# A change to a kernel

A Trainium2 kernel in raw Bass for eight cores. Each change is traced through the code before it is run; then its result is given, and at the end why.

## The inputs

From the reference program:

~~~python
D_MODEL = 1024
BATCH = 1
SEQ = 512
DEPTH = 2
N_MIXERS = 2
HEAD_DIM = 64
N_HEADS = D_MODEL // HEAD_DIM
DILATED_GROUPS = ((128, 1), (512, 4), (2048, 16))
N_GROUPS = len(DILATED_GROUPS)
ROPE_THETA = 500000.0
ROPE_DIM = HEAD_DIM // 4
BLK = 64
CONV_WIDTH = 3
FFN_HIDDEN = -(-8 * D_MODEL // (3 * 256)) * 256
NORM_EPS = 1e-6
NEG_INF = -1e30
kernel_name = "hybrid_dilated_attn_shortconv_adaln_encoder"
_drawn_inputs = setup_inputs
def setup_inputs(seed: int = 0) -> dict:
    key = jax.random.key(seed)
    ks = jax.random.split(key, 16)
    D, F = D_MODEL, FFN_HIDDEN
    n_a = (DEPTH + N_MIXERS - 1) // N_MIXERS
    n_b = DEPTH // N_MIXERS
    nrm = lambda k, shape, fan: jax.random.normal(k, shape, jnp.float32) * (fan ** -0.5)
    return {
        "x": jax.random.normal(ks[0], (BATCH, SEQ, D), jnp.float32),
        "c": jax.random.normal(ks[1], (BATCH, D), jnp.float32),
        "attn_w_qkv": nrm(ks[2], (n_a, D, N_GROUPS * 3 * D), D),
        "attn_w_o": nrm(ks[3], (n_a, D, D), D),
        "conv_w_in": nrm(ks[4], (n_b, D, 3 * D), D),
        "conv_w": nrm(ks[5], (n_b, CONV_WIDTH, D), CONV_WIDTH),
        "conv_w_out": nrm(ks[6], (n_b, D, D), D),
        "ada_w": nrm(ks[7], (DEPTH, D, 6 * D), D),
        "ada_b": 0.02 * jax.random.normal(ks[8], (DEPTH, 6 * D), jnp.float32),
        "norm_mix_g": 1.0 + 0.02 * jax.random.normal(ks[9], (DEPTH, D), jnp.float32),
        "norm_ffn_g": 1.0 + 0.02 * jax.random.normal(ks[10], (DEPTH, D), jnp.float32),
        "ffn_w_in": nrm(ks[11], (DEPTH, D, 2 * F), D),
        "ffn_w_out": nrm(ks[12], (DEPTH, F, D), F),
        "final_g": 1.0 + 0.02 * jax.random.normal(ks[13], (D,), jnp.float32),
    }
def setup_inputs(seed=0):
    import zlib
    import numpy as np
    out = dict(_drawn_inputs(seed))
    spreads = {}
    factors = {'norm_ffn_g': 2.885, 'norm_mix_g': 3.16, 'final_g': 2.779}
    for name, (base, spread) in spreads.items():
        noise = np.random.default_rng([zlib.crc32(name.encode()), seed]).standard_normal(out[name].shape)
        drawn = base * np.exp(spread * noise) if base else spread * noise
        out[name] = __import__('jax').numpy.asarray(drawn.astype(out[name].dtype))
    for name, factor in factors.items():
        out[name] = (out[name] * factor).astype(out[name].dtype)
    return out
~~~

## The kernel

This version passes the check below. Parts that the changes do not touch are left out, as marked.

~~~python
from contextlib import ExitStack
import numpy as np
import concourse.bass as bass
from concourse import mybir
F32 = mybir.dt.float32
F32R = mybir.dt.float32r
ALU = mybir.AluOpType
ACT = mybir.ActivationFunctionType
AXIS = mybir.AxisListType
P = 128
CORES = 8
D = 1024
S = 512
KT = D // P
F = 2816
FT = F // P
DH = 64
HEADS = D // DH
GROUPS = 3
EPS = 1e-6
SCALE = DH ** -0.5
NEG = -1e30
OWN = S // CORES
T = OWN + 2
REACH = 64
W0 = T + 2 * REACH
KEYS = 2 * S + W0
GROUP_ORDER = (1, 2, 0)
KCOL = {1: 0, 2: S, 0: 2 * S}
KLEN = {1: S, 2: S, 0: W0}
VTILE = {1: 0, 2: 4, 0: 8}
VTILES = 10
DILATION = (1, 4, 16)
QUARTERS = 4
QF = D // QUARTERS
SLAB = KT * QF
HALF = D // 2
# ... lines 38 to 49 stand in the diff
KEY_TILES = tuple(("K", g, pair) for g in (1, 0, 2) for pair in (0, 1))
TILES = (("V", 1, (0, 1)), ("V", 1, (2, 3)), ("Q", 1, 0), ("V", 2, (0, 1)), ("V", 2, (2, 3)), ("Q", 2, 0), ("Q", 0, 0),
# ... lines 52 to 56 left out
SLABS_Q = len(SLAB_ORDER)
QKV_SLABS = QUARTERS * SLABS_Q
SLAB_ORDERS = (SLAB_ORDER,) * (QUARTERS - 1) + (SLAB_ORDER_LAST,)
ALL_TILES = TILES * (QUARTERS - 1) + TILES_LAST
QKV_TILES = len(ALL_TILES)
LAST_START = (QUARTERS - 1) * NT
WO = QKV_SLABS
PAIRS = FT // 2
# ... lines 65 to 70 left out
SLABS = FFN_OUT1 + PAIRS
# ... lines 72 to 76 left out
FILL_BANKS = 3
HT_BANK = (3, 6)
DOWN_BANK = 4
NORM_BANK = 6
# ... lines 81 to 112 stand in the diff
    what, g, _ = ALL_TILES[j]
    return quarter(j) * SLABS_Q + SLAB_ORDERS[quarter(j)].index((what[0], g))
# ... lines 115 to 120 left out
def buffers(first, order, more=None):
# ... lines 122 to 124 left out
    slots, before, uses, last, count = [], [], [], {}, {}
# ... lines 126 to 134 left out
        last[slot] = n
        count[slot] = count.get(slot, 0) + 1
# ... lines 137 to 140 left out
HI_SLOT, HI_BEFORE, _ = buffers(HI1, range(HI1 + HI2))
def chunk_buffers():
    slots, before, uses, last, count = [], [], [], {}, {}
    for c in range(JOBS * KT):
        slot = c % (ARING + 2 * len(HEAD_SLOTS)) if c < HEAD_CHUNKS else (c - HEAD_CHUNKS) % ARING
        slots.append(slot)
        before.append(last.get(slot))
        last[slot] = c
        count[slot] = count.get(slot, 0) + 1
# ... lines 150 to 168 stand in the diff
HEAD_AT = ((NT, NT + 2, NT + 3), (NT + 2, NT + 4, NT + 5), (NT + 4, NT + 6, NT + 7), (NT + 6, NT + 8, NT + 9))
HEAD_AT_3RD = ((NT, NT + 2, NT + 3), (NT + 2, NT + 4, NT + 5), (NT + 4, NT + 6, NT + 8), (NT + 6, NT + 8, NT + 9))
HEAD_AT_LAST = ((12, 14, 17), (14, 16, 17), (15, 17, 18), (16, 18, 19))
def head_slots():
    at = {"S": {}, "T": {}, "V": {}}
    for q, heads in enumerate((HEAD_AT,) * (QUARTERS - 2) + (HEAD_AT_3RD, HEAD_AT_LAST)):
        for i in range(4):
            for name, slot in zip("STV", heads[i]):
                at[name].setdefault(q * NT + slot, []).append(4 * q + i)
    return at
AT = head_slots()
# ... lines 180 to 186 stand in the diff
            j = max(j, last_tile(HI_BEFORE[n]))
# ... lines 188 to 204 stand in the diff
            t = nc.alloc_sbuf_tensor_at(name, shape, dt, offset=at[0])
            at[0] += (4 * int(np.prod(shape[1:])) + 63) // 64 * 64
            return t
        def sem(name):
            return ctx.enter_context(nc.semaphore(name))
# ... lines 210 to 218 left out
        v_at = at[0]
        V = sb("values", [P, 2, VTILES, QF])
        prob_at = at[0]
# ... lines 222 to 233 stand in the diff
        cosT = sb("cos", [P, S])
# ... lines 235 to 237 left out
        ropeB = sb("rope_b", [P, S])
# ... lines 239 to 254 stand in the diff
        std = sb("rms", [T, 1])
# ... lines 256 to 260 left out
        rden = sb("denom_inv", [P, 2])
# ... lines 262 to 276 stand in the diff
            wlo2.append(sb(f"w_lo_more{i}", [P, SLAB], F32R))
        at[0] = k_at
        xall = sb("x_all", [P, KT, S])
        at[0] = v_at
        sqall = sb("squares_all", [P, KT, S])
        at[0] = prob_at
        stdall = sb("rms_all", [P, 2, S])
        ones = sb("ones", [P, P])
        assert at[0] <= ada_at
        at[0] = h_at
# ... lines 287 to 291 left out
        at[0] = k_at
# ... lines 293 to 298 left out
        at[0] = v_at + 4 * VTILES * QF
# ... lines 300 to 304 left out
        at[0] = ctok_at = v_at + 4 * (VTILES * QF + SLAB)
# ... lines 306 to 308 left out
        at[0] = ctok_at
        gu_low = sb("gate_up_low", [T, HALF])
        at[0] = prob_at + 4 * SLAB
# ... lines 312 to 316 left out
        at[0] = ada_at
        Sb2 = sb("probs_last", [P, KEYS])
        ps = ctx.enter_context(nc.psum_tensor("ps", [P, 8, 512], F32))
        flat = ps[:, :, :].rearrange("p b n -> p (b n)")
        raw_in = [sem(f"raw_in{i}") for i in range(RING + RING_MORE)]
        ada_in = [sem(f"ada_in{i}") for i in range(ARING + 2 * len(HEAD_SLOTS))]
        x_in = [sem(f"x_in{i}") for i in range(4)]
        xown_in = sem("xown_in")
        small_in = sem("small_in")
        tables_in = sem("tables_in")
# ... lines 327 to 355 stand in the diff
        qk_ready = sem("qk_ready")
# ... lines 357 to 365 left out
        o_ready = sem("o_ready")
# ... lines 367 to 415 left out
        counts = {s_: 0 for s_ in ("x", "hid", "both", "cu", "b")}
        sems = {"x": x_read, "hid": hidtok_ready, "both": both_ready, "cu": cu_ready, "b": b_ready}
        fill_read = []
        for slabs in FILLS:
# ... lines 420 to 431 left out
            fill_read.append((sems[what], counts[what]))
        def hi(n, cols):
            i = HI_SLOT[n]
            return whi1[:, i, cols] if i < HI1 else whi2[:, i - HI1, cols]
        def lo(n, cols):
            i = RAW_SLOT[n]
            return wlo1[:, i, cols] if i < RING else wlo2[i - RING][:, cols]
# ... lines 439 to 453 stand in the diff
            i = ADA_SLOT[c]
            if i < ARING:
                return aring[:, i, :]
            slot, a = divmod(i - ARING, 2)
            return raw1[:, HEAD_SLOTS[slot], a * D:a * D + D]
# ... lines 459 to 464 left out
        def cols_of(i):
            return slice(HALF * i, HALF * i + HALF)
        ALL = slice(0, SLAB)
        WIDE, NARROW = slice(0, T), slice(0, OWN)
        block = ctx.enter_context(nc.Block())
        @block.sync
        def _(sp):
            def load_slab(n):
                slot = RAW_SLOT[n]
# ... lines 474 to 485 stand in the diff
                    sp.wait_ge(pv_done, HEADS)
                elif slot == RING + 4:
                    sp.wait_ge(pv_done, HEADS - 4)
                elif slot == RING + 5:
                    sp.wait_ge(tile_done, last_tile(FFN_IN1 - 1))
# ... lines 491 to 502 stand in the diff
                load_chunk(c)
            load_slab(0)
            load_slab(1)
            for dst, src in ((cosT, rope[0]), (sinT, rope[1]), (mask, masks), (idn, ident), (cw, convw), (edge, edges)):
                sp.dma_start(dst[:, :], src).then_inc(tables_in, 16)
            c = 0
            for n in range(2, SLABS):
# ... lines 510 to 513 left out
                if RAW_BEFORE[n] == QKV_SLABS - 1:
                    sp.dma_start(x[:, :], xown).then_inc(xown_in, 16)
            for i in range(2):
# ... lines 517 to 560 stand in the diff
            def highs(upto):
                for n in range(highs_done[0], min(upto + 1, SLABS)):
                    if HI_BEFORE[n] is not None:
                        act.wait_ge(tile_done, last_tile(HI_BEFORE[n]))
                    elif n >= HI1:
                        act.wait_ge(tile_done, QKV_TILES)
                    act.wait_ge(raw_in[RAW_SLOT[n]], 16 * RAW_USE[n])
                    if n < SLABS - 1:
                        nc.scalar.copy(hi(n, ALL), raw(n, ALL)).then_inc(hi_ready, 1)
                    else:
# ... lines 571 to 577 stand in the diff
                nc.scalar.activation(sqall[:, k, :], xall[:, k, :], ACT.Square).then_inc(sqall_ready, 1)
            act.wait_ge(setup, 1)
            act.wait_ge(ssqall_ready, 1)
            nc.scalar.activation(stdall[:, 0, :], ps[:, NORM_BANK, :], ACT.Sqrt, bias=eps[:, 0:1],
                                 scale=1.0 / D).then_inc(stdall_ready, 1)
            act.wait_ge(gain_ready, 1)
            for k in range(KT):
# ... lines 585 to 592 stand in the diff
            highs(1)
# ... lines 594 to 605 left out
            def take_o(hd):
                act.wait_ge(pv_done, hd + 1)
                pair = hd // 2
                nc.scalar.copy(a_in[:, pair, 0:T], ps[:, OBANK, pair % 2 * T:pair % 2 * T + T]).then_inc(o_hi, 1)
            def take_spread(v, i, bank):
                act.wait_ge(spread_done, 2 * v + i + 1)
                nc.scalar.copy(gate_rows(v, WIDE, cols_of(i)), ps[WIDE, bank, :]).then_inc(gb_ready, 1)
            def high_rotated(j, count):
                what, g, part = ALL_TILES[j]
                act.wait_ge(rotated, count)
                for hd in (0, 1):
                    if what == "QT":
                        src = ropeA[half(hd), 0:2 * GROUPS * T].rearrange("p (a n) -> p a n", a=2 * GROUPS)
                        for i in (hd, 1 - hd):
                            nc.scalar.copy(q_hi[half(i), hd, :, :], src).then_inc(qk_hi, 1)
# ... lines 621 to 633 stand in the diff
                    take_pt(hd)
                for hd in AT["S"].get(j, ()):
                    probs(hd)
                for hd in AT["V"].get(j, ()):
                    if hd % 2:
# ... lines 639 to 649 stand in the diff
                if j >= QKV_TILES:
                    continue
                what, g, part = ALL_TILES[j]
                e = quarter(j) % 2
# ... lines 654 to 662 stand in the diff
                        act.wait_ge(qk_ready, QK_QUARTER * quarter(j))
                    i = GROUP_ORDER.index(g)
                    nc.scalar.copy(qtok[:, i, :], ps[WIDE, j % 2, 0:QF]).then_inc(q_copied, 1)
                if what == "V":
                    act.wait_ge(tile_done, j + 1)
                    n = len(part)
                    src = ps[:, j % 2, 0:n * QF].rearrange("p (a n) -> p a n", a=n)
                    v0 = VTILE[g] + part[0]
                    if g:
                        nc.scalar.copy(V[:, e, v0:v0 + n, :], src).then_inc(v_ready, 1)
                    else:
                        nc.scalar.copy(V[:, e, v0, :], src[:, 0, :]).then_inc(v_ready, 1)
                        nc.scalar.copy(V[0:W0 - P, e, v0 + 1, :], src[0:W0 - P, 1, :]).then_inc(v_ready, 1)
# ... lines 676 to 687 left out
            def norm(i, rows, next_slab, table):
# ... lines 689 to 693 left out
                nc.scalar.activation(std[rows, :], ssq[rows, 2:3], ACT.Sqrt, bias=eps[rows, 0:1],
                                     scale=1.0 / D).then_inc(std_ready, 1)
# ... lines 696 to 744 left out
            def take_cu(i):
# ... lines 746 to 748 left out
                src = ps[:, HT_BANK[i % 2], 0:2 * T].rearrange("p (a n) -> p a n", a=2)
# ... lines 750 to 754 left out
            for i in range(QUARTERS):
# ... lines 756 to 760 left out
                nc.scalar.copy(ctok[:, :], ps[WIDE, FILL_OF[n] % FILL_BANKS, 0:QF]).then_inc(c_ready, 1)
# ... lines 762 to 766 left out
                nc.scalar.copy(btok[NARROW, :], ps[NARROW, FILL_OF[n + 2] % FILL_BANKS, 0:QF]).then_inc(b_ready, 1)
# ... lines 768 to 774 left out
            for i in range(2):
                take_low(6 + i, SLABS - 1, DOWN_BANK + i)
# ... lines 777 to 783 stand in the diff
                dve.wait_ge(link_dve, links[0])
            def lows(upto):
                for n in range(lows_done[0], min(upto + 1, SLABS)):
                    lows_done[0] = n + 1
# ... lines 788 to 852 stand in the diff
                                               in1=hh[:, k, :].bitcast(F32), op0=ALU.add,
                                               op1=ALU.subtract).then_inc(hlo_dve, 1)
# ... lines 855 to 858 left out
            def rotate(j, count):
# ... lines 860 to 862 left out
                src, a, b = ps[:, j % 2, 0:n], ropeA[:, 0:n], ropeB[:, 0:n]
# ... lines 864 to 869 left out
                nc.vector.stream_shuffle(b, src, swap).then_inc(qk_read, 1)
# ... lines 871 to 873 left out
                dve.wait_ge(rotated, count)
            def low_rotated(j, highs):
                what, g, part = ALL_TILES[j]
                for hd in (0, 1):
                    own, other = half(hd), half(1 - hd)
                    if what == "QT":
                        dve.wait_ge(qk_hi, highs + 2 * hd + 2)
                        src = ropeA[own, 0:2 * GROUPS * T].rearrange("p (a n) -> p a n", a=2 * GROUPS)
                        ins = nc.vector.tensor_tensor(q_lo[own, hd, :, :], src, q_hi[own, hd, :, :].bitcast(F32),
                                                      ALU.subtract)
                    else:
                        dve.wait_ge(qk_hi, highs + hd + 1)
                        cols = slice(KCOL[g], KCOL[g] + KLEN[g])
                        ins = nc.vector.tensor_tensor(K[other, part, hd, cols], ropeA[own, 0:KLEN[g]],
                                                      K[own, part, hd, cols].bitcast(F32), ALU.subtract)
                    ins.then_inc(qk_ready, 1)
            def masked(hd):
# ... lines 891 to 898 stand in the diff
                    dve.wait_ge(pt_done, hd)
# ... lines 900 to 903 left out
            def normalise(hd):
# ... lines 905 to 907 left out
                nc.vector.tensor_scalar(probs_at(hd)[WIDE, :], probs_at(hd)[WIDE, :], rden[WIDE, b:b + 1], None,
                                        ALU.mult).then_inc(prob_ready, 1)
            def low_o(hd):
                pair = hd // 2
# ... lines 912 to 923 stand in the diff
                for hd in AT["S"].get(j, ()):
                    masked(hd)
                    for i in chunks[:1]:
                        chunk(HEAD_CHUNKS + i)
                    chunks = chunks[1:]
                    normalise(hd)
# ... lines 930 to 950 stand in the diff
                    if len(halves) == 2 and i == 0:
# ... lines 952 to 955 left out
                    src = ps[rows, banks[i], :]
                    g = gate_rows(v, rows, cols_of(i))
                    if rows is NARROW:
                        dve.wait_ge(low_ready, r + i - 3)
                        nc.vector.tensor_tensor(a, src, low_rows[rows, cols_of(i)], ALU.add).then_inc(x_read, 1)
                        dve.wait_ge(x_read, r + i + 1)
                        link(nc.vector.tensor_tensor(a, a, g, ALU.mult))
                    else:
                        nc.vector.tensor_tensor(a, src, g, ALU.mult).then_inc(x_read, 1)
                        dve.wait_ge(x_read, r + i + 1)
                    xh = x[rows, cols_of(i)]
                    nc.vector.tensor_tensor(xh, xh, a, ALU.add).then_inc(x_upd, 1)
# ... lines 968 to 1063 left out
            for i in range(QUARTERS):
# ... lines 1065 to 1070 left out
                nc.vector.scalar_tensor_tensor(out=cutok[:, :], in0=ctok[:, :], scalar=edge[:, 0:1],
                                               in1=ps[WIDE, FILL_OF[n] % FILL_BANKS, QF:2 * QF],
                                               op0=ALU.mult, op1=ALU.mult).then_inc(cu_ready, 1)
# ... lines 1074 to 1083 left out
            ffn(1, FFN_IN1, FFN_OUT1, NARROW)
            residual(6, SLABS - 1, (DOWN_BANK, DOWN_BANK + 1), NARROW, 3, (0, 1))
# ... lines 1086 to 1120 stand in the diff
                if hd:
                    pe.wait_ge(s_read, hd)
                for i, g in enumerate(GROUP_ORDER):
                    out_ = ps[WIDE, SBANK + i, 0:KLEN[g]]
# ... lines 1125 to 1128 left out
            def transpose(hd):
                pe.wait_ge(prob_ready, hd + 1)
                if hd:
                    pe.wait_ge(pt_ready, hd)
                for i in range(VTILES):
                    n = min(P, KEYS - i * P)
                    a = i % PT_PER_BANK * T
                    last = nc.tensor.transpose(ps[0:n, PTBANK + i // PT_PER_BANK, a:a + T],
                                               probs_at(hd)[WIDE, i * P:i * P + n], idn[WIDE, WIDE])
                last.then_inc(pt_done, 1)
            def values(hd):
# ... lines 1140 to 1146 stand in the diff
                    last = nc.tensor.matmul(ps[half(hd % 2), OBANK, pair % 2 * T:pair % 2 * T + T],
                                            V[0:n, qd % 2, i, col:col + DH], PT[0:n, hd % 2, i, :],
# ... lines 1149 to 1155 left out
            def tile(j):
# ... lines 1157 to 1182 left out
                for a in range(len(part)) if what == "V" else ():
                    t0 = part[a] * P
                    rows = min(P, KLEN[g] - t0)
                    for k in range(KT):
# ... lines 1187 to 1189 left out
                        last = three(ps[0:rows, bank, a * QF:a * QF + QF], hh[:, k, t0:t0 + rows],
                                     hl[:, k, t0:t0 + rows], hi(n, w), lo(n, w), k == 0, k == KT - 1)
                last.then_inc(tile_done, 1)
# ... lines 1193 to 1199 stand in the diff
                    last = nc.tensor.matmul(ps[WIDE, bank, m * P:m * P + P], src[:, k:k + 1].to_broadcast([P, T]),
# ... lines 1201 to 1203 left out
            for k in range(KT):
                pe.wait_ge(sqall_ready, k + 1)
# ... lines 1206 to 1213 stand in the diff
                for hd in AT["T"].get(j, ()):
# ... lines 1215 to 1222 stand in the diff
                    for i in range(2):
                        pe.wait_ge(*tile_read[QKV_TILES - 1 - (QKV_TILES - 1 - i) % 2])
                        spread(0, i, i)
            def product(n, parts, rows, ready=None, per=1, between=None):
# ... lines 1227 to 1232 left out
                for k in range(KT):
# ... lines 1234 to 1238 left out
                    if rows is NARROW:
                        out_ = ps[0:2 * m, f % FILL_BANKS, col:col + QF]
# ... lines 1241 to 1269 left out
            def ffn(layer, n_in, n_out, rows, normed):
# ... lines 1271 to 1277 left out
                for s in range(PAIRS):
                    n = n_out + s
                    weights(n)
# ... lines 1281 to 1288 stand in the diff
                            first, stop = k == 0, k == FT - 1
                            if rows is NARROW:
                                out_ = ps[0:2 * m, DOWN_BANK + hf, :]
# ... lines 1292 to 1343 left out
    qt, masks = tok[:T, None], np.full((T, KEYS), NEG, np.float32)
# ... lines 1345 to 1351 left out
    rope = np.zeros((2, P, S), np.float32)
    rope[0] = 1
# ... lines 1354 to 1357 left out
    edges = np.ones((T, 1), np.float32)
    edges[OWN] = core != 0
# ... lines 1360 to 1364 left out
def weight_stream(qkv, wo, ffn_in, ffn_out, conv_in, conv_out):
    qkv = qkv.reshape(D, GROUPS, 3, D)
    out = []
    for qd in range(QUARTERS):
        cols = slice(qd * QF, qd * QF + QF)
# ... lines 1370 to 1374 left out
        out.append(np.stack([g, u], axis=1).reshape(FT, P, SLAB))
# ... lines 1376 to 1378 left out
    out.append(np.stack([c, u, b], axis=1).reshape(-1, P, SLAB))
# ... lines 1380 to 1384 left out
def feature_major(v):
    return np.ascontiguousarray(v.reshape(-1, P).T)
def kernel(x, c, attn_w_qkv, attn_w_o, conv_w_in, conv_w, conv_w_out, ada_w, ada_b, norm_mix_g, norm_ffn_g,
           ffn_w_in, ffn_w_out, final_g):
    import concourse.bacc as bacc
    from concourse.bass_utils import run_bass_kernel_spmd
# ... lines 1391 to 1405 stand in the diff
    ident = np.eye(P, dtype=np.float32)
    maps = []
    for core in range(CORES):
        masks, rope, edges = core_constants(core)
        x = a["x"][0][core_tokens(core)]
        xT = np.ascontiguousarray(x.T.reshape(KT, P, S).transpose(1, 0, 2))
        maps.append({"xT": xT, "xown": np.ascontiguousarray(x[:T]), **shared, "masks": masks, "rope": rope, "ident": ident, "edges": edges})
    nc = bacc.Bacc("TRN2", target_bir_lowering=False, num_devices=CORES)
    args = [nc.dram_tensor(k, v.shape, mybir.dt.from_np(v.dtype), kind="ExternalInput").ap()
            for k, v in maps[0].items()]
    args.append(nc.dram_tensor("y", (OWN, D), F32, kind="ExternalOutput").ap())
# ... lines 1417 to 1419 left out
~~~

## The check

Each version is built for the chip and then run in the instruction-level simulator with its race detector on. The run must end, and the outputs must be finite and agree with the reference within bounds. A version can fail by a data race, a semaphore race, a deadlock, NaN or inf, wrong values, a read of memory that it has not written, or a refusal by the build. The simulator fills memory that was never written with NaN and refuses most reads of bytes that still belong to an earlier tile.

## Change 1, to the kernel above

~~~diff
--- before.py
+++ after.py
@@ -38,12 +38,10 @@
 RING, RING_MORE = 6, 6
 LATER_ORDER = (10, 0, 1, 2, 3, 4, 6, 5, 8, 7, 9)
 HI1, HI2 = 3, 2
-POOL_LO = 768
-ARING = 3
+ARING = 6
 HEAD_SLOTS = (2, 3, 4, 5)
 JOBS = 12
 FIRST_JOBS = 2
-POOL_JOBS = (3, 6, 8, 11)
 JOB_VEC = (1, 0, 2, 3, 4, 5, 7, 6, 8, 9, 10, 11)
 SLAB_ORDER = (("V", 1), ("Q", 1), ("V", 2), ("Q", 2), ("Q", 0), ("V", 0), ("K", 1), ("K", 0), ("K", 2))
 SLAB_ORDER_LAST = (("V", 1), ("Q", 1), ("Q", 2), ("Q", 0), ("V", 0), ("K", 1), ("K", 2), ("K", 0), ("V", 2))
@@ -81,32 +79,17 @@
 SBANK, PTBANK, OBANK = 2, 5, 7
 SPREADS = ((1, 2), (3, 4))
 SPREAD_BANKS = ((2, 3, 4, 5), (0, 1, 2, 3))
-ADA_COL = 256
-ROWS = D // ADA_COL * KT
 PT_PER_BANK = VTILES // 2
 SH1, SC1, G1, SH2, SC2, G2 = (KT * n for n in range(6))
 L1 = 6 * KT
 GATES = (G1, G2, L1 + G1, L1 + G2, None)
-SLOT_CHUNKS = ((2, 0), (2, 0), (1, 0), (2, 0), (2, 0), (1, 0), (0, 1), (1, 1), (0, 1), (0, 1), (0, 1), (1, 0), (0, 1),
-               (0, 1), (0, 1))
-SLOT_CHUNKS_LAST = ((2, 0), (2, 0), (1, 0), (1, 0), (1, 1), (2, 1), (0, 1), (1, 1), (1, 2), (0, 1), (1, 1), (0, 0),
-                    (0, 0), (0, 0), (0, 0), (0, 0), (0, 0))
-def chunk_order():
-    chunks = [divmod(c, KT) for c in range(FIRST_JOBS * KT)]
-    slots = []
-    left = [iter([(job, k) for job in range(FIRST_JOBS, JOBS) if (job in POOL_JOBS) == by_pool for k in range(KT)])
-            for by_pool in (False, True)]
-    for slot, counts in enumerate(SLOT_CHUNKS * (QUARTERS - 1) + SLOT_CHUNKS_LAST):
-        for queue, n in zip(left, counts):
-            chunks += [next(queue) for _ in range(n)]
-            slots += [slot] * n
-    assert len(chunks) == JOBS * KT
-    return chunks, slots
-CHUNKS, CHUNK_SLOT = chunk_order()
+SLOT_CHUNKS = (2, 2, 1, 2, 2, 1, 1, 2, 1, 1, 1, 1, 1, 1, 1)
+SLOT_CHUNKS_LAST = (2, 2, 1, 1, 2, 3, 1, 2, 3, 1, 2, 0, 0, 0, 0, 0, 0)
+CHUNKS = [divmod(c, KT) for c in range(JOBS * KT)]
+CHUNK_SLOT = [slot for slot, n in enumerate(SLOT_CHUNKS * (QUARTERS - 1) + SLOT_CHUNKS_LAST) for _ in range(n)]
 CHUNK_LAG = 3
 HEAD_CHUNKS = FIRST_JOBS * KT
-SCALE_CHUNK = KT + 3
-REDUCE_LAG = 3
+assert len(CHUNK_SLOT) + HEAD_CHUNKS == len(CHUNKS)
 def quarter(j):
     return min(j // NT, QUARTERS - 1)
 def tile_slab(j):
@@ -150,19 +133,6 @@
         uses.append(count[slot])
     return slots, before, uses
 ADA_SLOT, ADA_BEFORE, ADA_USE = chunk_buffers()
-def chunks_by_now(c):
-    by_pool = CHUNKS[c][0] in POOL_JOBS
-    return sum((job in POOL_JOBS) == by_pool for job, _ in CHUNKS[:c + 1])
-def sum_buffers():
-    slots, before, last, n = [], [], {}, 0
-    for job in range(JOBS):
-        slot = 2 if job in POOL_JOBS else n % 2
-        n += job not in POOL_JOBS
-        slots.append(slot)
-        before.append(last.get(slot))
-        last[slot] = job
-    return slots, before
-ACC_SLOT, ACC_BEFORE = sum_buffers()
 def head_chunks(slot):
     own = [ARING + 2 * HEAD_SLOTS.index(slot) + i for i in range(2)]
     return max(c for c in range(HEAD_CHUNKS) if ADA_SLOT[c] in own) + 1
@@ -180,7 +150,7 @@
 SLOTS = max(AT["V"]) + 1
 TAIL = SLOTS - QKV_TILES
 def split_slots():
-    highs, accs, reduced, reduced_at, j = {}, {}, {}, {}, 0
+    highs, j = {}, 0
     for n in range(2, QKV_SLABS + HI1 + HI2):
         j = max(j, first_tile(n - 2) if n - 2 < QKV_SLABS else QKV_TILES)
         if HI_BEFORE[n] is not None:
@@ -188,17 +158,10 @@
         elif n >= HI1:
             j = max(j + 1, QKV_TILES + 1)
         highs.setdefault(j, []).append(n)
-    for job in range(FIRST_JOBS, JOBS):
-        first, done = (CHUNK_SLOT[CHUNKS.index((job, k)) - HEAD_CHUNKS] for k in (0, KT - 1))
-        assert ACC_BEFORE[job] is None or ACC_BEFORE[job] < FIRST_JOBS or first > reduced_at[ACC_BEFORE[job]]
-        acc_at = max(done, reduced_at.get(job - 1, 0)) + 1
-        reduced_at[job] = acc_at + REDUCE_LAG
-        accs.setdefault(acc_at, []).append(job)
-        reduced.setdefault(reduced_at[job], []).append(job)
-    return highs, accs, reduced
-HIGHS_AT, ACC_AT, JOB_SLOT = split_slots()
+    return highs
+HIGHS_AT = split_slots()
 SPREAD_SLOT = QKV_TILES
-def encoder(nc, xT, xown, cT, wstream, adaw, adab, gains, diags, convw, masks, rope, ident, edges, yout):
+def encoder(nc, xT, xown, cb, wstream, adaw, adab, gains, convw, masks, rope, ident, edges, yout):
     with ExitStack() as ctx:
         at = [(nc.sbuf_base + 63) // 64 * 64]
         def sb(name, shape, dt=F32):
@@ -222,12 +185,10 @@
         Sb = sb("probs", [P, KEYS])
         ada_at = at[0]
         aring = sb("ada_ring", [P, ARING, D])
-        acc_at = at[0]
-        acc = sb("ada_acc", [P, 3, D])
         a_at = at[0]
         a_in = sb("act_parts", [P, KT, 2 * T], F32R)
-        acc_hi_at = at[0]
-        acc_hi = sb("ada_acc_hi", [P, D], F32R)
+        cond_at = at[0]
+        cond = sb("cond", [P, D])
         q_hi = sb("queries_hi", [P, 2, 2 * GROUPS, T], F32R)
         q_lo = sb("queries_lo", [P, 2, 2 * GROUPS, T], F32R)
         rope_at = at[0]
@@ -239,16 +200,13 @@
         mask_at = at[0]
         mask = sb("mask", [T, KEYS])
         PT = sb("probs_t", [P, 2, VTILES, T])
-        assert min(rope_at - acc_hi_at, mask_at - rope_at, at[0] - mask_at) >= 4 * SLAB
+        assert min(rope_at - cond_at, mask_at - rope_at, at[0] - mask_at) >= 4 * SLAB
         modv = sb("mod", [P, JOBS * KT])
         bias = sb("ada_bias", [P, JOBS * KT])
-        cond = sb("cond", [P, KT])
         gain = sb("gains", [P, 5 * KT])
         aff = sb("mod_gain", [P, 4 * KT])
         cw = sb("conv_w", [P, 3 * KT])
         edge = sb("edges", [T, 1])
-        ones_r = sb("ones_among_zeros", [P, 2 * P - ROWS], F32R)
-        diag = sb("diag", [P, ROWS])
         idn = sb("ident", [P, P])
         eps = sb("eps", [P, 1])
         ssq = sb("square_sums", [T, 3])
@@ -262,15 +220,11 @@
         assert at[0] <= nc.sbuf_usable_end, (at[0], nc.sbuf_usable_end)
         at[0] = ring_at
         wlo1 = sb("w_lo", [P, RING, SLAB], F32R)
-        at[0] = acc_at
-        acc_lo = sb("ada_acc_lo", [P, 3, D], F32R)
         at[0] = rot_at
         qtok = sb("queries_by_token", [T, GROUPS, QF])
         assert at[0] <= mask_at
-        at[0] = acc_hi_at
-        sums = sb("ada_sums", [P, QF])
         raw2, wlo2 = [], []
-        for i, a in enumerate((rope_at, acc_hi_at, prob_at, mask_at, v_at, v_at + 4 * VTILES * QF)):
+        for i, a in enumerate((rope_at, cond_at, prob_at, mask_at, v_at, v_at + 4 * VTILES * QF)):
             at[0] = a
             raw2.append(sb(f"w_raw_more{i}", [P, SLAB]))
             at[0] = a
@@ -327,29 +281,19 @@
         cond_ready = sem("cond_ready")
         setup = sem("setup")
         zeroed = sem("zeroed")
-        ada_acc = sem("ada_acc")
-        ada_scaled = sem("ada_scaled")
-        ada_acc_half = sem("ada_acc_half")
-        ada_acc_pool = sem("ada_acc_pool")
-        ada_red = sem("ada_red")
-        sums_read = sem("sums_read")
         mod_ready = sem("mod_ready")
         sqall_ready = sem("sqall_ready")
         ssqall_ready = sem("ssqall_ready")
         stdall_ready = sem("stdall_ready")
-        rstdall_ready = sem("rstdall_ready")
         xnall_ready = sem("xnall_ready")
         gain_ready = sem("gain_ready")
         xgall_ready = sem("xgall_ready")
         hhi_ready = sem("hhi_ready")
         hlo_dve = sem("hlo_dve")
-        acc_hi_ready = sem("acc_hi_ready")
-        acc_lo_ready = sem("acc_lo_ready")
         rotated = sem("rotated")
         qk_hi = sem("qk_hi")
         hi_ready = sem("hi_ready")
-        lo_pool = sem("lo_pool")
-        lo_dve = sem("lo_dve")
+        lo_ready = sem("lo_ready")
         tile_done = sem("tile_done")
         q_copied = sem("q_copied")
         qk_read = sem("qk_read")
@@ -439,15 +383,6 @@
         def raw(n, cols):
             i = RAW_SLOT[n]
             return raw1[:, i, cols] if i < RING else raw2[i - RING][:, cols]
-        def summed(c):
-            job, k = CHUNKS[c]
-            if job not in POOL_JOBS:
-                return ada_acc, chunks_by_now(c)
-            if k == 0:
-                return ada_scaled, chunks_by_now(c)
-            return ada_acc_pool, sum(job in POOL_JOBS and k > 0 for job, k in CHUNKS[:c + 1])
-        def vector_summed(job):
-            return summed(CHUNKS.index((job, KT - 1)))
         def out_half(part, hf):
             return part(SLABS - 1, ALL).rearrange("p (a n) -> p a n", a=2)[:, :, cols_of(hf)]
         def ada(c):
@@ -474,12 +409,12 @@
                 if RAW_BEFORE[n] is not None:
                     sp.wait_ge(tile_done, last_tile(RAW_BEFORE[n]))
                 elif slot in HEAD_SLOTS:
-                    sp.wait_ge(ada_acc, head_chunks(slot))
+                    sp.wait_ge(mod_ready, head_chunks(slot))
                 elif slot == RING:
                     sp.wait_ge(qk_ready, QUARTERS * QK_QUARTER)
                 elif slot == RING + 1:
                     sp.wait_ge(s_done, HEADS)
-                    sp.wait_ge(mod_ready, JOBS)
+                    sp.wait_ge(mod_ready, JOBS * KT)
                 elif slot == RING + 2:
                     sp.wait_ge(pt_done, HEADS)
                 elif slot == RING + 3:
@@ -491,12 +426,11 @@
                 sp.dma_start(raw(n, ALL), wstream[n]).then_inc(raw_in[slot], 16)
             def load_chunk(c):
                 if ADA_BEFORE[c] is not None:
-                    sp.wait_ge(*summed(ADA_BEFORE[c]))
+                    sp.wait_ge(mod_ready, ADA_BEFORE[c] + 1)
                 sp.dma_start(ada(c), adaw[CHUNKS[c]]).then_inc(ada_in[ADA_SLOT[c]], 16)
-            sp.dma_start(cond[:, :], cT).then_inc(small_in, 16)
+            sp.dma_start(cond[:, :], cb).then_inc(small_in, 16)
             sp.dma_start(bias[:, :], adab).then_inc(small_in, 16)
             sp.dma_start(gain[:, :], gains).then_inc(small_in, 16)
-            sp.dma_start(diag[:, :], diags).then_inc(small_in, 16)
             for i in range(4):
                 sp.dma_start(xall[:, 2 * i:2 * i + 2, :], xT[:, 2 * i:2 * i + 2, :]).then_inc(x_in[i], 16)
             for c in range(HEAD_CHUNKS):
@@ -517,44 +451,6 @@
                 sp.wait_ge(fin_ready, i + 1)
                 sp.dma_start(yout[:, cols_of(i)], xn[NARROW, cols_of(i)]).then_inc(out_done, 16)
             sp.wait_ge(out_done, 32)
-        @block.gpsimd
-        def _(pool):
-            pool.wait_ge(rstdall_ready, 1)
-            for k in range(KT):
-                nc.gpsimd.tensor_tensor(xall[:, k, :], xall[:, k, :], stdall[:, 1, :], ALU.mult).then_inc(xnall_ready, 1)
-            def low(n):
-                cols = ALL if n < QKV_SLABS else slice(0, POOL_LO)
-                pool.wait_ge(hi_ready, n + 1)
-                nc.gpsimd.tensor_tensor(lo(n, cols), raw(n, cols), hi(n, cols).bitcast(F32),
-                                        ALU.subtract).then_inc(lo_pool, 1)
-            def chunk(c):
-                job, k = CHUNKS[c]
-                if k:
-                    sem_, count = summed(c)
-                    a = acc[:, ACC_SLOT[job], :]
-                    pool.wait_ge(ada_scaled, chunks_by_now(c))
-                    if count > 1:
-                        pool.wait_ge(ada_acc_pool, count - 1)
-                    nc.gpsimd.tensor_tensor(a, a, ada(c), ALU.add).then_inc(ada_acc_pool, 1)
-            low(0)
-            low(1)
-            for j in range(SLOTS):
-                for n in HIGHS_AT.get(j, ()):
-                    low(n)
-                for job in ACC_AT.get(j, ()):
-                    pool.wait_ge(acc_hi_ready, job - FIRST_JOBS + 1)
-                    b = ACC_SLOT[job]
-                    nc.gpsimd.tensor_tensor(acc_lo[:, b, :], acc[:, b, :], acc_hi[:, :].bitcast(F32),
-                                            ALU.subtract).then_inc(acc_lo_ready, 1)
-                for i, slot in enumerate(CHUNK_SLOT):
-                    if slot == j and CHUNKS[HEAD_CHUNKS + i][0] in POOL_JOBS:
-                        chunk(HEAD_CHUNKS + i)
-            for n in range(QKV_SLABS + HI1 + HI2, SLABS - 1):
-                low(n)
-            for hf in range(2):
-                pool.wait_ge(hi_ready, SLABS + hf)
-                nc.gpsimd.tensor_tensor(out_half(lo, hf)[:, 0, :], out_half(raw, hf)[:, 0, :],
-                                        out_half(hi, hf)[:, 0, :].bitcast(F32), ALU.subtract).then_inc(lo_pool, 1)
         @block.scalar
         def _(act):
             highs_done = [0]
@@ -571,7 +467,7 @@
                         for hf in range(2):
                             nc.scalar.copy(out_half(hi, hf), out_half(raw, hf)).then_inc(hi_ready, 1)
                     highs_done[0] = n + 1
-            act.wait_ge(small_in, 64)
+            act.wait_ge(small_in, 48)
             nc.scalar.activation(cond[:, :], cond[:, :], ACT.Silu).then_inc(cond_ready, 1)
             for k in range(KT):
                 act.wait_ge(x_in[k // 2], 16)
@@ -585,8 +481,8 @@
                 act.wait_ge(xnall_ready, k + 1)
                 nc.scalar.activation(xall[:, k, :], xall[:, k, :], ACT.Copy, scale=aff[:, k:k + 1]).then_inc(xgall_ready, 1)
             highs(0)
-            act.wait_ge(mod_ready, FIRST_JOBS)
             for k in range(KT):
+                act.wait_ge(mod_ready, KT + k + 1)
                 act.wait_ge(xgall_ready, k + 1)
                 nc.scalar.activation(hh[:, k, :], xall[:, k, :], ACT.Identity,
                                      bias=modv[:, SH1 + k:SH1 + k + 1]).then_inc(hhi_ready, 1)
@@ -621,13 +517,6 @@
                     else:
                         n = KLEN[g]
                         nc.scalar.copy(K[half(hd), part, hd, KCOL[g]:KCOL[g] + n], ropeA[half(hd), 0:n]).then_inc(qk_hi, 1)
-            def scale_chunk(c):
-                job, k = CHUNKS[c]
-                act.wait_ge(ada_in[ADA_SLOT[c]], 16 * ADA_USE[c])
-                if k == 0 and ACC_BEFORE[job] is not None:
-                    act.wait_ge(ada_red, ACC_BEFORE[job] + 1)
-                dst = ada(c) if k else acc[:, ACC_SLOT[job], :]
-                nc.scalar.activation(dst, ada(c), ACT.Copy, scale=cond[:, k:k + 1]).then_inc(ada_scaled, 1)
             rotations = 0
             for j in range(SLOTS):
                 for hd in AT["T"].get(j, ()):
@@ -639,11 +528,6 @@
                         take_o(hd)
                 for n in HIGHS_AT.get(j, ()):
                     highs(n)
-                for job in ACC_AT.get(j, ()):
-                    act.wait_ge(*vector_summed(job))
-                    if job > FIRST_JOBS:
-                        act.wait_ge(mod_ready, job)
-                    nc.scalar.copy(acc_hi[:, :], acc[:, ACC_SLOT[job], :]).then_inc(acc_hi_ready, 1)
                 if j == SPREAD_SLOT + 1:
                     for i in range(2):
                         take_spread(0, i, i)
@@ -654,9 +538,6 @@
                 if what in ("QT", "K"):
                     rotations += 1
                     high_rotated(j, rotations)
-                for i, slot in enumerate(CHUNK_SLOT):
-                    if slot == j and CHUNKS[HEAD_CHUNKS + i][0] in POOL_JOBS:
-                        scale_chunk(HEAD_CHUNKS + i)
                 if what == "Q":
                     act.wait_ge(tile_done, j + 1)
                     if quarter(j):
@@ -777,7 +658,7 @@
             norm(3, NARROW, None, None)
         @block.vector
         def _(dve):
-            links, lows_done = [0], [QKV_SLABS]
+            links, lows_done = [0], [0]
             def link(ins):
                 links[0] += 1
                 ins.then_inc(link_dve, 1)
@@ -788,65 +669,38 @@
                     if n == SLABS - 1:
                         for hf in range(2):
                             dve.wait_ge(hi_ready, SLABS + hf)
-                            nc.vector.tensor_tensor(out_half(lo, hf)[:, 1, :], out_half(raw, hf)[:, 1, :],
-                                                    out_half(hi, hf)[:, 1, :].bitcast(F32),
-                                                    ALU.subtract).then_inc(lo_dve, 1)
+                            nc.vector.tensor_tensor(out_half(lo, hf), out_half(raw, hf), out_half(hi, hf).bitcast(F32),
+                                                    ALU.subtract).then_inc(lo_ready, 1)
                         continue
-                    cols = slice(POOL_LO, SLAB)
                     dve.wait_ge(hi_ready, n + 1)
-                    nc.vector.tensor_tensor(lo(n, cols), raw(n, cols), hi(n, cols).bitcast(F32),
-                                            ALU.subtract).then_inc(lo_dve, 1)
+                    nc.vector.tensor_tensor(lo(n, ALL), raw(n, ALL), hi(n, ALL).bitcast(F32),
+                                            ALU.subtract).then_inc(lo_ready, 1)
             def chunk(c):
                 job, k = CHUNKS[c]
                 dve.wait_ge(ada_in[ADA_SLOT[c]], 16 * ADA_USE[c])
-                src, a = ada(c), acc[:, ACC_SLOT[job], :]
-                if c < HEAD_CHUNKS:
-                    for half_done, w in ((ada_acc_half, cols_of(0)), (ada_acc, cols_of(1))):
-                        if k == 0:
-                            nc.vector.tensor_scalar(a[:, w], src[:, w], cond[:, 0:1], None, ALU.mult).then_inc(half_done, 1)
-                        else:
-                            dve.wait_ge(half_done, c)
-                            nc.vector.scalar_tensor_tensor(out=a[:, w], in0=src[:, w], scalar=cond[:, k:k + 1],
-                                                           in1=a[:, w], op0=ALU.mult, op1=ALU.add).then_inc(half_done, 1)
-                elif k == 0:
-                    if ACC_BEFORE[job] is not None:
-                        dve.wait_ge(ada_red, ACC_BEFORE[job] + 1)
-                    nc.vector.tensor_scalar(a, src, cond[:, 0:1], None, ALU.mult).then_inc(ada_acc, 1)
-                else:
-                    dve.wait_ge(ada_acc, chunks_by_now(c) - 1)
-                    nc.vector.scalar_tensor_tensor(out=a, in0=src, scalar=cond[:, k:k + 1], in1=a,
-                                                   op0=ALU.mult, op1=ALU.add).then_inc(ada_acc, 1)
-            def mod_add(job):
-                dve.wait_ge(ada_red, job + 1)
-                by_row = sums[:, :].rearrange("p (r m) -> p r m", m=KT)
-                nc.vector.tensor_tensor(by_row, ps[:, OBANK, ADA_COL:].rearrange("p (r m) -> p r m", m=KT),
-                                        diag[:, :].unsqueeze(2).broadcast_to([P, ROWS, KT]),
-                                        ALU.mult).then_inc(sums_read, 1)
-                m = slice(KT * JOB_VEC[job], KT * JOB_VEC[job] + KT)
-                dve.wait_ge(sums_read, job + 1)
-                link(nc.vector.tensor_reduce(modv[:, m], sums[:, :].rearrange("p (r m) -> p m r", m=KT), AXIS.X, ALU.add))
-                nc.vector.tensor_tensor(modv[:, m], modv[:, m], bias[:, m], ALU.add).then_inc(mod_ready, 1)
-                dve.wait_ge(mod_ready, job + 1)
+                m = KT * JOB_VEC[job] + k
+                nc.vector.tensor_tensor_reduce(ada(c), ada(c), cond[:, :], 1.0, bias[:, m:m + 1], ALU.mult, ALU.add,
+                                               modv[:, m:m + 1]).then_inc(mod_ready, 1)
             def mod_gain(i, vec):
                 g = slice(KT * i, KT * i + KT)
+                dve.wait_ge(mod_ready, KT * JOB_VEC.index(vec // KT) + KT)
                 nc.vector.scalar_tensor_tensor(out=aff[:, g], in0=modv[:, vec:vec + KT], scalar=1.0, in1=gain[:, g],
                                                op0=ALU.add, op1=ALU.mult).then_inc(gain_ready, 1)
                 dve.wait_ge(gain_ready, i + 1)
             nc.vector.memset(eps[:, :], EPS)
             link(nc.vector.memset(ones[:, :], 1.0))
-            link(nc.vector.memset(ones_r[:, :].bitcast(F32), 0.0))
-            link(nc.vector.memset(ones_r[:, P - ROWS:P].bitcast(F32), 1.0))
             nc.vector.memset(turn[:, :], 0.0).then_inc(setup, 1)
             dve.wait_ge(cond_ready, 1)
             for c in range(HEAD_CHUNKS):
                 chunk(c)
                 if c == 4:
                     dve.wait_ge(stdall_ready, 1)
-                    nc.vector.reciprocal(stdall[:, 1, :], stdall[:, 0, :]).then_inc(rstdall_ready, 1)
-                if c == SCALE_CHUNK:
-                    mod_add(0)
+                    link(nc.vector.reciprocal(stdall[:, 1, :], stdall[:, 0, :]))
+                if 5 <= c < 5 + KT:
+                    xk = xall[:, c - 5, :]
+                    nc.vector.tensor_tensor(xk, xk, stdall[:, 1, :], ALU.mult).then_inc(xnall_ready, 1)
+                if c == KT:
                     mod_gain(0, SC1)
-            mod_add(1)
             for k in range(KT):
                 dve.wait_ge(hhi_ready, k + 1)
                 nc.vector.scalar_tensor_tensor(out=hl[:, k, :], in0=xall[:, k, :], scalar=modv[:, SH1 + k:SH1 + k + 1],
@@ -891,8 +745,7 @@
                 b = hd % 2
                 dve.wait_ge(s_done, hd + 1)
                 if hd == HEADS - 3:
-                    dve.wait_ge(*vector_summed(JOBS - 1))
-                    dve.wait_ge(*vector_summed(POOL_JOBS[-1]))
+                    dve.wait_ge(mod_ready, JOBS * KT)
                 elif hd > HEADS - 4:
                     dve.wait_ge(pt_done, hd - 1)
                 elif hd >= 1:
@@ -912,12 +765,12 @@
                 dve.wait_ge(o_hi, pair + 1)
                 nc.vector.tensor_tensor(a_in[:, pair, T:2 * T], ps[:, OBANK, pair % 2 * T:pair % 2 * T + T],
                                         a_in[:, pair, 0:T].bitcast(F32), ALU.subtract).then_inc(o_ready, 1)
+            lows(1)
             dve.wait_ge(zeroed, 2)
             dve.wait_ge(tables_in, 6 * 16)
             c, count, highs, made = 0, 0, 0, 0
             for j in range(SLOTS):
-                chunks = [i for i, slot in enumerate(CHUNK_SLOT)
-                          if slot == j and CHUNKS[HEAD_CHUNKS + i][0] not in POOL_JOBS]
+                chunks = [i for i, slot in enumerate(CHUNK_SLOT) if slot == j]
                 for hd in AT["V"].get(j, ()):
                     if hd % 2 and j < QKV_TILES:
                         low_o(hd)
@@ -930,21 +783,21 @@
                 for hd in AT["V"].get(j, ()):
                     if hd % 2 and j >= QKV_TILES:
                         low_o(hd)
-                for job in JOB_SLOT.get(j, ()):
-                    mod_add(job)
+                for n in HIGHS_AT.get(j, ()):
+                    lows(n)
+                for i in chunks[:-1]:
+                    chunk(HEAD_CHUNKS + i)
                 if j < QKV_TILES and ALL_TILES[j][0] in ("K", "QT"):
                     count += 1
                     if made:
                         dve.wait_ge(qk_ready, made)
                     rotate(j, count)
-                for i in chunks:
+                for i in chunks[-1:]:
                     chunk(HEAD_CHUNKS + i)
                 if j < QKV_TILES and ALL_TILES[j][0] in ("K", "QT"):
                     low_rotated(j, highs)
                     highs += 4 if ALL_TILES[j][0] == "QT" else 2
                     made += 2
-                if j >= QKV_TILES:
-                    lows(WO + j - QKV_TILES)
             def residual(r, n, banks, rows, v, halves):
                 dve.wait_ge(gb_ready, 2 * v + 2)
                 for i in halves:
@@ -1086,35 +939,9 @@
             norm(3, NARROW, None, None)
         @block.tensor
         def _(pe):
-            pairs_done, jobs_done = [0], [0]
-            def o_bank_read(jobs):
-                if jobs:
-                    pe.wait_ge(sums_read, jobs)
-                if pairs_done[0]:
-                    pe.wait_ge(o_ready, pairs_done[0])
-            def reduce_ada(job):
-                pe.wait_ge(*vector_summed(job))
-                o_bank_read(job)
-                if job >= FIRST_JOBS:
-                    pe.wait_ge(acc_lo_ready, job - FIRST_JOBS + 1)
-                out_ = ps[:, OBANK, ADA_COL:]
-                quarters = D // ADA_COL
-                for m in range(quarters):
-                    w = slice(m * ADA_COL, m * ADA_COL + ADA_COL)
-                    a = P - ROWS - m * ROWS
-                    rows = ones_r[:, a:a + P]
-                    first, stop = m == 0, m == quarters - 1
-                    if job < FIRST_JOBS:
-                        last = nc.tensor.matmul(out_, rows.bitcast(F32), acc[:, ACC_SLOT[job], w], start=first, stop=stop)
-                        continue
-                    nc.tensor.matmul(out_, rows, acc_hi[:, w], start=first, stop=False)
-                    last = nc.tensor.matmul(out_, rows, acc_lo[:, ACC_SLOT[job], w], start=False, stop=stop)
-                last.then_inc(ada_red, 1)
-                jobs_done[0] = job + 1
+            pairs_done = [0]
             def weights(n):
-                pe.wait_ge(lo_pool, n + 1)
-                if n >= QKV_SLABS:
-                    pe.wait_ge(lo_dve, n - QKV_SLABS + 1)
+                pe.wait_ge(lo_ready, n + 1)
             def scores(hd):
                 qd, pair, b = hd // 4, hd // 2 % 2, hd % 2
                 pe.wait_ge(qk_ready, keys_ready[2 * qd + pair])
@@ -1140,7 +967,8 @@
                 qd, pair = hd // 4, hd // 2
                 pe.wait_ge(pt_ready, hd + 1)
                 pe.wait_ge(v_ready, values_ready[qd])
-                o_bank_read(jobs_done[0])
+                if pairs_done[0]:
+                    pe.wait_ge(o_ready, pairs_done[0])
                 col = (hd % 4) * DH
                 for i in range(VTILES):
                     n = min(P, KEYS - i * P)
@@ -1193,7 +1021,7 @@
             def spread(v, hf, bank):
                 vec = GATES[v]
                 if vec is not None:
-                    pe.wait_ge(mod_ready, JOB_VEC.index(vec // KT) + 1)
+                    pe.wait_ge(mod_ready, KT * JOB_VEC.index(vec // KT) + KT)
                 src = gain[:, 4 * KT:5 * KT] if vec is None else modv[:, vec:vec + KT]
                 for m in range(4):
                     k = 4 * hf + m
@@ -1206,8 +1034,6 @@
                 last = nc.tensor.matmul(ps[:, NORM_BANK, :], ones[:, :], sqall[:, k, :], start=(k == 0),
                                         stop=(k == KT - 1))
             last.then_inc(ssqall_ready, 1)
-            for job in range(FIRST_JOBS):
-                reduce_ada(job)
             for j in range(SLOTS):
                 for hd in AT["S"].get(j, ()):
                     scores(hd)
@@ -1215,8 +1041,6 @@
                     transpose(hd)
                 for hd in AT["V"].get(j, ()):
                     values(hd)
-                for job in JOB_SLOT.get(j, ()):
-                    reduce_ada(job)
                 if j < QKV_TILES:
                     tile(j)
                 if j == SPREAD_SLOT:
@@ -1281,8 +1105,7 @@
                     pe.wait_ge(hid_lo, layer * PAIRS + s + 1)
                     for hf in range(2):
                         if n == SLABS - 1 and hf:
-                            pe.wait_ge(lo_pool, SLABS + 1)
-                            pe.wait_ge(lo_dve, SLABS + 1 - QKV_SLABS)
+                            pe.wait_ge(lo_ready, SLABS + 1)
                         for a in range(2):
                             k = 2 * s + a
                             w = slice(a * D + hf * HALF, a * D + hf * HALF + HALF)
@@ -1391,15 +1214,14 @@
     a = {k: np.asarray(v) for k, v in locals().items() if k not in ("bacc", "run_bass_kernel_spmd")}
     gains = np.concatenate([feature_major(g) for g in (a["norm_mix_g"][0], a["norm_ffn_g"][0], a["norm_mix_g"][1],
                                                        a["norm_ffn_g"][1], a["final_g"])], axis=1)
-    vecs = a["ada_w"].reshape(2, KT, P, 6, KT, P).transpose(0, 3, 1, 2, 5, 4).reshape(JOBS, KT, P, D)
+    vecs = a["ada_w"].reshape(2, D, 6, KT, P).transpose(0, 2, 3, 4, 1).reshape(JOBS, KT, P, D)
     shared = {
-        "cT": feature_major(a["c"][0]),
+        "cb": np.broadcast_to(a["c"][0], (P, D)),
         "wstream": weight_stream(a["attn_w_qkv"][0], a["attn_w_o"][0], a["ffn_w_in"], a["ffn_w_out"],
                                  a["conv_w_in"][0], a["conv_w_out"][0]),
         "adaw": vecs[list(JOB_VEC)],
         "adab": feature_major(a["ada_b"]),
         "gains": gains,
-        "diags": (np.arange(P)[:, None] % ROWS == np.arange(ROWS)).astype(np.float32),
         "convw": a["conv_w"][0].reshape(3, KT, P).transpose(2, 1, 0).reshape(P, 3 * KT),
     }
     shared = {k: np.ascontiguousarray(v) for k, v in shared.items()}
~~~

### Trace

1. Hunks in order.
- Constants: `ARING` 3 to 6; the Pool constants go. `SLOT_CHUNKS` becomes one count per slot, and `CHUNKS` is in job order.
- `chunks_by_now`, `sum_buffers` and the acc/reduce scheduling go; `split_slots` returns only `highs`.
- SBUF: `acc`, `acc_hi`, `acc_lo`, `sums`, `ones_r`, `diag` go; `cond` becomes `[P, D]` at the old `acc_hi` place.
- Semaphores: the acc family and `rstdall_ready` go; `lo_pool`/`lo_dve` merge into `lo_ready`; `mod_ready` now counts chunks.
- SP: waits rescaled, the `diags` DMA dropped. The Pool block is removed.
- ACT: `small_in` 48, per-column `mod_ready` wait, no scaling or `acc_hi` copies.
- DVE: whole lows from slab 0, `tensor_tensor_reduce` per chunk, the x normalisation, new order inside slots.
- PE: no `reduce_ada`, `lo_ready` waits. Host: `adaw` transposed, `cb` broadcast.

2. Chunk totals. `SLOT_CHUNKS` sums to 20, three times 60. `SLOT_CHUNKS_LAST` sums to 2+2+1+1+2+3+1+2+3+1+2 = 20. With `HEAD_CHUNKS` 16 the total is 96 = 12·8, so the assert holds. The old pair sums give the same count in every slot (for example (1,1) at slot 7 and 2 now), so `CHUNK_SLOT` is unchanged in effect.

3. Host layout. `reshape(2, D, 6, KT, P).transpose(0, 2, 3, 4, 1)` gives (layer, vector, k, p, d), so `adaw[job, k]` has output feature k·128+p on partition p and input d along the row. `cond` holds c[d] on every partition. The sum over the row is the wanted modulation, written to column `KT * JOB_VEC[job] + k`. `feature_major(ada_b)` puts feature k·128+p of that vector in the same column of `bias`. Values agree.

4. The new operation: `tensor_tensor_reduce(ada(c), ada(c), cond, 1.0, bias[:, m:m+1], ALU.mult, ALU.add, modv[:, m:m+1])`. Both tensor inputs are fp32 in SBUF starting at partition 0, the scalar is [P, 1] fp32, and the elementwise output lies exactly on its own input. The different-quadrant hang named by the Trainium skill's VectorE page cannot arise with equal start partitions. The skill does not say whether this builder takes a pointer as the initial value; the arguments read consistently as scale, initial value, two ops, accumulator. A residual risk remains here.

5. Ring slots. Head: `c % 14`; chunks 0..13 take slots 0..13, chunks 14 and 15 take 0 and 1. Chunk 16 takes slot 0 with before 14, chunk 18 takes slot 2 with before 2, and chunk 95 takes (79 % 6) = 1 with before 89. `load_chunk` waits `mod_ready >= before+1`. Does `mod_ready` count chunks in order? DVE issues the S-slot chunk first, then `chunks[:-1]`, then `chunks[-1:]`, always ascending. Each DMA semaphore has one load in flight, because the reload waits for the consumer. `head_chunks(2)` is 8 (chunks 6 and 7), `head_chunks(5)` is 14; those waits cover the bytes of `raw1` slots 2..5. `ada_in` has 6+8 = 14 entries. Closed.

6. SP deadlock? The interleaving lines of slab and chunk loads are left out. Since `CHUNK_SLOT` has the same entries, a chunk load now waits on the chunk six back, where it formerly waited on one of a three-deep ring. That is looser. In the head, chunk 14 waits for `mod_ready` 1, which needs the cond, bias and gain loads and chunk 0, all issued earlier. No cycle appears.

7. Start of DVE. `small_in` receives three DMAs, 48; ACT waits 48 and then raises `cond_ready`, so `bias` and `gain` are also covered for DVE. At c=4 the wait on `stdall_ready` needs x, squares and the PE sum, none of which needs a later chunk. `link` waits for the reciprocal. c=5..12 multiplies x slices 0..7; the ACT squares finished before `stdall_ready`. ACT then needs `gain_ready` 1, from c=8, where `mod_gain` waits 8·0+8 = 8. All eight `xnall_ready` increments occur without DVE waiting on ACT. Closed.

8. Shift column. ACT waits `KT + k + 1`: k=0 gives 9, meaning chunk 8, which is job 1, vector 0, k=0; k=7 gives 16. DVE reads the same column for `hl` only after `hhi_ready`, so its own write is covered through ACT. Later `mod_gain` on L1 scale waits 8·6+8 = 56. The L1 shift ends at 64; DVE waits for 96 at head 13, long before layer 1.

9. Is that 96 reachable? `masked` for hd=13 stands at slot 45+14 = 59; chunk 95 is at slot 45+10 = 55 on the same queue, with no dependency on slot 59. It protects `Sb2` (1218·4 = 4872 bytes at `ada_at`), which overlays ring slots 0 and 1. Slab slot `RING+1` over `cond` and the queries waits `s_done` 16 and `mod_ready` 96, which covers the last `cond` read.

10. Space. The ring grows by 3·4096 = 12288 bytes and `acc` of 12288 is gone, so `a_at` does not move. `cond` replaces `acc_hi` byte for byte. `ones_r` (224·4 = 896), `diag` and the small `cond` are freed. `rope_at - cond_at` is 4096 plus two query blocks of 3168, each rounded up to 3200, above 8192. Nothing overflows.

11. Lows. `lo_ready` rises once per slab in order and twice for the last, so `weights(n)` at n+1 and the second half at `SLABS + 1` match. `lo` lies on the raw bytes, and `hi_ready` n+1 orders ACT's raw read before the DVE write. PE reads after `lo_ready`, and a reload waits on `tile_done`. The two output halves touch disjoint columns.

12. Can DVE block on `lows` in a slot? DVE at slot j waits for ACT's `highs` at slot j, which come after ACT's probs and take_o. Probs need `masked`, issued earlier by DVE in that slot; take_o needs PE values, whose `o_ready` comes from earlier slots. `highs` needs at most tile j-1. Tile j needs lows, and those precede `rotate(j)`. At slots 57, 58 and 62..64 the slabs 36..40 are taken at ACT's own places; `lows(upto)` in later unprinted calls resumes from `lows_done`. The early `lows(1)` needs only `highs(1)`, issued by ACT after its hh loop, whose DVE partner is earlier. No cycle.

13. PSUM and setup. Inside the slot loop, removing `reduce_ada` leaves `OBANK` with values only, guarded by `o_ready` before the next write; ACT's copy is followed by `o_hi` before the DVE read. `spread` for G1 waits 8·2+8 = 24, long met. Removed memsets concern `ones_r` only; `ones` keeps its link before `setup`. No remaining printed reader names a deleted buffer.

14. Weighing. No fault was met. The riskiest new access is the in-place reduce over a ring of six reused by DMA, closed by `sp.wait_ge(mod_ready, ADA_BEFORE[c] + 1)` with in-order counts. What remains is the acceptance of the reduce instruction with a pointer initial value. The forecast is a pass.

Verdict before the run: it passes the check (chance of passing: 86 in 100).

### Result

The version passed the check. It also gave the right result on a Trainium2 chip.

## Why change 1 passed

A near version failed with a data race:

~~~text
RaceCondition: Single-core race (core 0)
WRITE(ada_ring_56) without proper synchronization with prior op WRITE(ada_ring_56) which is DVE instruction #61, but this WRITE is only synchronized with DVE instructions through #60. The current op is SDMA packets on HWDGE queue of SP (qSPDynamicHW) engines 0,1,2,3,4,5,6,7,8,9,10,11,12,13,14,15 (#43 on engine 0).
[cut]
~~~

From that version to this one:

~~~diff
--- before.py
+++ after.py
@@ -88,5 +88,5 @@
 CHUNKS = [divmod(c, KT) for c in range(JOBS * KT)]
 CHUNK_SLOT = [slot for slot, n in enumerate(SLOT_CHUNKS * (QUARTERS - 1) + SLOT_CHUNKS_LAST) for _ in range(n)]
-CHUNK_LAG = 5
+CHUNK_LAG = 3
 HEAD_CHUNKS = FIRST_JOBS * KT
 assert len(CHUNK_SLOT) + HEAD_CHUNKS == len(CHUNKS)
@@ -786,5 +786,5 @@
                 for n in HIGHS_AT.get(j, ()):
                     lows(n)
-                for i in chunks[1:]:
+                for i in chunks[:-1]:
                     chunk(HEAD_CHUNKS + i)
                 if j < QKV_TILES and ALL_TILES[j][0] in ("K", "QT"):
@@ -793,5 +793,5 @@
                         dve.wait_ge(qk_ready, made)
                     rotate(j, count)
-                for i in chunks[:1]:
+                for i in chunks[-1:]:
                     chunk(HEAD_CHUNKS + i)
                 if j < QKV_TILES and ALL_TILES[j][0] in ("K", "QT"):
~~~

The delicate point is that `mod_ready` became a single count of finished chunks. `load_chunk` reuses a ring slot after `sp.wait_ge(mod_ready, ADA_BEFORE[c] + 1)`. That value proves chunk `ADA_BEFORE[c]` finished only if DVE issues chunks in ascending order, since its queue is in order (skill page: strict FIFO).

This version keeps the order. The S-slot chunk comes first, then `chunks[:-1]`, then `chunks[-1:]`.

The near version issued `chunks[1:]` before `rotate` and `chunks[:1]` after it, so a two-chunk slot with no score head (`AT["S"]`) ran backwards. In slot 0, chunk 17 would bring `mod_ready` to 17 and chunk 16 to 18. Chunk 22 reuses chunk 16's ring slot and waits for 17, which chunk 17 already met.

The message shows this shortfall: an SP DMA write to the ada ring, ordered through DVE #60 but not against the write of #61. `tensor_tensor_reduce` writes its product over `ada(c)`, hence write against write. That #61 is chunk 16 and the DMA is chunk 22 is likely, as the message names neither.

`CHUNK_LAG` also differs, but its use stands in left-out lines. It cannot mend the order of the increments.

The instruction that step 4 doubted was accepted, and the chip gave the right result.

The trace in hindsight. Step 5 decided it: it asked whether `mod_ready` counts chunks in order and closed that with the three issue points, exactly what the near version broke.

Step 6 is false in "a chunk load now waits on the chunk six back" and "That is looser". Six back holds from chunk 22 on. Chunk 16 now waits on 14, where the old ring of 3+8 slots made it wait on 11; chunk 17 waits on 15 instead of 12. Both waits are tighter, yet safe.

Step 6 also rested on the left-out SP interleaving, and step 12 on left-out lines for slabs 36 and 37, whose slots cannot be derived from the print.

The result settles the doubt of steps 4 and 14 about a pointer initial value in `tensor_tensor_reduce`.

To carry over. When one counter replaces per-buffer progress and a DMA reload waits for index plus one, list every place that issues the counted operations within a slot and check that their indices rise, above all where a list is split around another instruction.
